# A change to a kernel

A Trainium2 kernel in raw Bass. Each change is traced through the code before it is run; then its result is given, and at the end why.

## The inputs

From the reference program:

~~~python
D_MODEL = 1024
BATCH = 1
SEQ = 128
DEPTH = 2
DEC_BATCH = 1
DEC_SEQ = 256
PAST_LEN = 128
GRID_W = 64
A_WIDTH = D_MODEL // 4
B_WIDTH = D_MODEL // 4
C_WIDTH = D_MODEL // 2
MIX_WIDTH = A_WIDTH + B_WIDTH + C_WIDTH
N_HEADS_ATTN = 8
HEAD_DIM = C_WIDTH // N_HEADS_ATTN
POOL_WINDOWS = (2, 4, 8, 16)
N_POOL_GROUPS = 4
POOL_GROUP_C = B_WIDTH // N_POOL_GROUPS
NA_ROWS_MAX = 8
NA_COLS = 16
NA_QB = NA_COLS
NA_KB = 2 * NA_COLS
PEER_HEADS = 8
PEER_KEYS = 128
PEER_EXPERTS = PEER_KEYS * PEER_KEYS
PEER_TOPK = 16
PEER_QDIM = 256
PEER_HALF = PEER_QDIM // 2
PEER_CHUNK = 128
IN_COLS = 3 * A_WIDTH + B_WIDTH + 3 * C_WIDTH
IN_SPLITS = [A_WIDTH, 2 * A_WIDTH, 3 * A_WIDTH, 3 * A_WIDTH + B_WIDTH,
             3 * A_WIDTH + B_WIDTH + C_WIDTH, 3 * A_WIDTH + B_WIDTH + 2 * C_WIDTH]
N_MOD = 6
EPS = 1e-6
NEG_INF = -1e30
kernel_name = 'hybrid_conv_pool_natten_peer_diffusion_step'
_drawn_inputs = setup_inputs
def setup_inputs(seed: int = 0) -> dict:
    key = jax.random.key(seed)
    ks = jax.random.split(key, 21)
    nrm = jax.random.normal
    f32 = jnp.float32
    D = D_MODEL
    return {
        'x_prompt': nrm(ks[0], (BATCH, SEQ, D), f32),
        'x_sample': nrm(ks[1], (DEC_BATCH, DEC_SEQ, D), f32),
        'c': nrm(ks[2], (DEC_BATCH, D), f32),
        'cache_k': nrm(ks[3], (DEC_BATCH, DEPTH, N_HEADS_ATTN, PAST_LEN, HEAD_DIM), f32),
        'cache_v': nrm(ks[4], (DEC_BATCH, DEPTH, N_HEADS_ATTN, PAST_LEN, HEAD_DIM), f32),
        'c_ctx': nrm(ks[5], (D,), f32),
        'norm1_g': 1.0 + 0.1 * nrm(ks[6], (DEPTH, D), f32),
        'norm2_g': 1.0 + 0.1 * nrm(ks[7], (DEPTH, D), f32),
        'w_ada': nrm(ks[8], (DEPTH, D, N_MOD * D), f32) * (0.5 * D ** -0.5),
        'b_ada': 0.02 * nrm(ks[9], (DEPTH, N_MOD * D), f32),
        'w_in': nrm(ks[10], (DEPTH, D, IN_COLS), f32) * D ** -0.5,
        'conv_w': nrm(ks[11], (DEPTH, 3, A_WIDTH), f32) * 3 ** -0.5,
        'pool_w': nrm(ks[12], (DEPTH, N_POOL_GROUPS, POOL_GROUP_C, POOL_GROUP_C), f32) * POOL_GROUP_C ** -0.5,
        'pool_scale': 1.0 + 0.1 * nrm(ks[13], (DEPTH, B_WIDTH), f32),
        'rpb': 0.1 * nrm(ks[14], (DEPTH, N_HEADS_ATTN, 2 * NA_ROWS_MAX - 1, 2 * NA_COLS - 1), f32),
        'w_out': nrm(ks[15], (DEPTH, MIX_WIDTH, D), f32) * MIX_WIDTH ** -0.5,
        'peer_wq': nrm(ks[16], (DEPTH, D, PEER_HEADS * PEER_QDIM), f32) * D ** -0.5,
        'peer_subkeys': nrm(ks[17], (DEPTH, PEER_HEADS, 2, PEER_KEYS, PEER_HALF), f32) * PEER_HALF ** -0.5,
        'peer_u': nrm(ks[18], (DEPTH, PEER_EXPERTS, D), f32) * D ** -0.5,
        'peer_v': nrm(ks[19], (DEPTH, PEER_EXPERTS, D), f32) * 0.5,
        'final_g': 1.0 + 0.1 * nrm(ks[20], (D,), f32),
    }
def setup_inputs(seed=0):
    import zlib
    import numpy as np
    out = dict(_drawn_inputs(seed))
    spreads = {}
    factors = {'rpb': 7.575}
    for name, (base, spread) in spreads.items():
        noise = np.random.default_rng([zlib.crc32(name.encode()), seed]).standard_normal(out[name].shape)
        drawn = base * np.exp(spread * noise) if base else spread * noise
        out[name] = __import__('jax').numpy.asarray(drawn.astype(out[name].dtype))
    for name, factor in factors.items():
        out[name] = (out[name] * factor).astype(out[name].dtype)
    return out
~~~

## The kernel

This version passes the check below. Parts that the changes do not touch are left out, as marked.

~~~python
from contextlib import ExitStack
import numpy as np
import concourse.bass as bass
from concourse import mybir
F32 = mybir.dt.float32
F32R = mybir.dt.float32r
U32 = mybir.dt.uint32
BF16 = mybir.dt.bfloat16
ALU = mybir.AluOpType
ACT = mybir.ActivationFunctionType
AX = mybir.AxisListType
P = 128
D = 1024
KC = D // P
DEPTH = 2
TCTX, TLAT = 128, 256
T = TCTX + TLAT
TB = T // P
SEGS = ((0, TCTX), (TCTX, T))
EPS = 1e-6
WCOLS = 256
AW = D // 4
CW = D // 2
NH, HD = 8, 64
SCALE = HD ** -0.5
GRID = 64
ROWS = TLAT // GRID
NCOLS = 16
DR, DC = 15, 31
TPW = 2 * GRID - 1
KEYS = TLAT + 128
PAD = 8
PW = T + 4 * PAD
SEG_AT = (PAD, TCTX + 3 * PAD)
PH, TOPK, NK = 8, 16, 128
HP = 2 * PH
NB = NK
G = 4
NG = NB // G
NEG = -3.0e38
ROW_ADA, ROW_G1, ROW_G2, ROW_PS, ROW_CONV, ROW_FG, NROWS = 0, 48, 56, 64, 66, 72, 80
SH1, SC1, GT1, SH2, SC2, GT2 = (KC * i for i in range(6))
C_ID, C_ONE, C_IOTA, C_FLIP, C_MASK, C_RCNT = 0, 128, 256, 384, 512, 576
NCONST = C_RCNT + 2 * T
# ... lines 45 to 50 left out
W_PER = W_SK0 + 2
WR = 4
U_PER = NB // 2
V_PER = 2 * NG
SP_OUT0, SP_WQ0 = 2 * N_IN, 2 * (N_IN + N_OUT)
N_SPLIT = SP_WQ0 + 2 * N_WQ
assert W_PER % WR == 0 and U_PER % WR == 0 and V_PER % WR == 0
FILLS = (W_PER + U_PER + V_PER) // WR
ADA_TURN = 18
OUT_AHEAD = 21
TOPK_STEPS, GATE_STEPS = 16, 16
EXP_STEP = 11
PIECES = 8
ALONE = NB - 8
ROUTE_STEPS = 15
BASE = 16512
class Signal:
    def __init__(self, nc, ctx, name, per, credit=0):
        self.sem = ctx.enter_context(nc.semaphore(name))
        self.per, self.credit = per, credit
    def at(self, l, k):
        return l * self.per + (self.credit + k)
class Chain:
    def __init__(self, eng, sig, base, per):
        self.eng, self.sem, self.base, self.per, self.n = eng, sig.sem, base, per, 0
    def then(self, ins, passed=None):
        self.n += 1
        ins.then_inc(self.sem, 1)
        self.eng.wait_ge(self.sem, self.base + self.n)
        if passed is not None:
            self.eng.sem_inc(passed.sem, 1)
    def close(self):
        assert self.n == self.per, (self.n, self.per)
def build(nc, x_prompt, x_sample, c, cache_k, cache_v, c_ctx, norm1_g, norm2_g, w_ada, b_ada, w_in, conv_w,
# ... lines 85 to 87 left out
    place = [BASE]
    def at(name, shape, dtype=F32, offset=None):
        size = (2 if dtype == BF16 else 4) * int(np.prod(shape[1:]))
        if offset is None:
            offset = place[0]
            place[0] += -(-size // 32) * 32
        assert offset + size <= nc.sbuf_usable_end, (name, offset + size)
        return nc.alloc_sbuf_tensor_at(name, list(shape), dtype, offset=offset)
# ... lines 96 to 100 left out
    vecs = at("vecs", [P, NROWS])
    silu_c = at("silu_c", [P, KC, 32])
    mods = at("mods", [P, 6 * KC, 2])
    gs = at("gs", [P, 2, KC, 2])
# ... lines 105 to 128 left out
    norm_t = at("norm_t", [P, 3, T])
# ... lines 130 to 168 left out
    ps = ctx.enter_context(nc.psum_tensor([P, 8, 512], F32))
    tab_dram = nc.dram_tensor("bias_scratch", (NH * DR, TPW), F32)
    gate_dram = nc.dram_tensor("gate_scratch", (NK, P, T), F32).ap()
    act_dram = nc.dram_tensor("act_scratch", (NB, P, T), F32).ap()
# ... lines 173 to 179 left out
    def S(name, per, credit=0):
        return Signal(nc, ctx, name, per, credit)
# ... lines 182 to 189 left out
    vec_tr = S("vec_tr", 1, credit=1)
    vec_rdy = S("vec_rdy", 1)
    w_ld = [S(f"w_ld{i}", 16 * FILLS) for i in range(WR)]
    mix_ld = S("mix_ld", 16)
    iota_rdy = S("iota_rdy", 0)
    w_used = S("w_used", W_PER)
    sq_rdy = S("sq_rdy", 2 * KC)
    sum_mm = S("sum_mm", 2)
    var_rdy = S("var_rdy", 2)
    std_rdy = S("std_rdy", 2)
    xn_rdy = S("xn_rdy", 2 * 4)
    h_rdy = S("h_rdy", 2 * 4)
    norm_ch = S("norm_ch", 2 * 5)
    ada_evac = S("ada_evac", 2)
    ada_tr = S("ada_tr", 2)
    mods_rdy = S("mods_rdy", 2)
    mods_ch = S("mods_ch", 2)
    sh_rdy = S("sh_rdy", 3 * 4)
    sl_rdy = S("sl_rdy", 3 * 4)
    ch_rdy = S("ch_rdy", N_SPLIT)
    cl_rdy = S("cl_rdy", N_SPLIT)
    pj_mm = S("pj_mm", 22)
    pj_evac = S("pj_evac", 22, credit=2)
    kc_mm = S("kc_mm", 1)
    kc_evac = S("kc_evac", 1)
# ... lines 215 to 229 left out
    NU = 3 * NH
# ... lines 231 to 255 left out
    NQ = T // 4
# ... lines 257 to 262 left out
    ut_mm = S("ut_mm", 2 * NB)
# ... lines 264 to 273 left out
    NV = 2 * NB
# ... lines 275 to 288 left out
    block = ctx.enter_context(nc.Block())
    def seg_cols(v):
        return slice(SEGS[v][0], SEGS[v][1])
    def ada_tile(slot):
        return wring[:, slot].rearrange("p k n -> p (k n)").rearrange("p (k n) -> p k n", k=KC // 2)
    def split_tile(M):
        if M < SP_OUT0:
            return W_IN0 + M // 2
        if M < SP_WQ0:
            return W_OUT0 + (M - SP_OUT0) // 2
        return W_WQ0 + (M - SP_WQ0) // 2
    def split_source(M):
        return wring[:, split_tile(M) % WR, :, (M % 2) * P:(M % 2 + 1) * P]
    def unit(n):
        head, b = divmod(n, 3)
        return head, b, (3 if b else 1), slice(b * P, (b + 1) * P)
    def s_bank(n):
        return (0, 1, 6)[n % 3]
    def output_units(eng, unit_step):
        with eng.Fori(0, NG // 2 - 1) as i:
            for n in range(4 * G):
                unit_step(i, n, False)
        for n in range(4 * G):
            unit_step(NG // 2 - 1, n, True)
    @block.sync
    def _(sp):
# ... lines 315 to 320 left out
        with sp.Fori(0, DEPTH) as l:
# ... lines 322 to 326 left out
            sp.dma_start(vec_nat[ROW_CONV:ROW_CONV + 6], conv_w[l].rearrange("w (k p) -> (w k) p", p=P)) \
              .then_inc(vec_ld.sem, 16)
            sp.dma_start(vec_nat[ROW_FG:ROW_FG + 8], final_g.rearrange("(k p) -> k p", p=P)) \
              .then_inc(vec_ld.sem, 16)
            for n in range(W_PER):
                for first, count, ada in ((0, N_ADA1, 0), (W_ADA2, N_ADA2, N_ADA1)):
                    if first <= n < first + count:
                        cols, half = divmod(n - first + ada, 2)
                        tile = w_ada[l, half * (D // 2):(half + 1) * (D // 2)].rearrange(
                            "(k p) n -> p k n", p=P)[:, :, cols * 512:(cols + 1) * 512]
                        dst = ada_tile(n % WR)
                for first, count, src in ((W_IN0, N_IN, w_in), (W_OUT0, N_OUT, w_out), (W_WQ0, N_WQ, peer_wq)):
                    if first <= n < first + count:
                        tile = src[l].rearrange("(k p) n -> p k n", p=P)[:, :, (n - first) * WCOLS:
                                                                         (n - first + 1) * WCOLS]
                        dst = wring[:, n % WR]
                if n >= W_SK0:
                    tile = peer_subkeys[l].rearrange("h q k d -> k (h q) d")[:, (n - W_SK0) * 8:
                                                                             (n - W_SK0 + 1) * 8]
                    dst = wring[:, n % WR].rearrange("p k n -> p (k n)")[:, 0:8 * P] \
                        .rearrange("p (s d) -> p s d", s=8)
                if n < WR:
                    sp.wait_ge(vlo_rdy.sem, vlo_rdy.at(l, G * (n + 1 - WR)))
                else:
                    sp.wait_ge(w_used.sem, w_used.at(l, n + 1 - WR))
                sp.dma_start(dst, tile).then_inc(w_ld[n % WR].sem, 16)
            def load_u(n, slot):
                sp.dma_start(wring[:, slot].rearrange("p k n -> p (k n)").rearrange("p (b d) -> p b d", b=2),
                             peer_u[l, bass.ds(n * (2 * P), 2 * P)].rearrange("(b p) d -> p b d", b=2)) \
                  .then_inc(w_ld[slot].sem, 16)
            def store_gates(tb, piece):
                keys = slice(piece * (NK // PIECES), (piece + 1) * (NK // PIECES))
                sp.dma_start(gate_dram[keys, :, bass.ds(tb * P, P)].rearrange("a b t -> b a t"), g_all[:, keys]) \
                  .then_inc(g_st.sem, 16)
            for n in range(WR):
                sp.wait_ge(w_used.sem, w_used.at(l, W_PER + n + 1 - WR))
                load_u(n, n)
            def more_u(i, gates_of=None, piece=0):
                for s in range(WR):
                    sp.wait_ge(ut_mm.sem, ut_mm.at(l, 0) + (i * (4 * WR) + 4 * (s + 1 - WR)))
                    load_u(i * WR + s, s)
                    if gates_of is not None:
                        store_gates(gates_of, piece + s)
            more_u(1)
            more_u(2)
            with sp.Fori(0, TB) as tb:
                more_u(tb * 4 + 3)
                more_u(tb * 4 + 4)
                sp.wait_ge(gq_evac.sem, gq_evac.at(l, 0) + (tb + 1) * (NQ // TB))
                more_u(tb * 4 + 5, tb, 0)
                more_u(tb * 4 + 6, tb, WR)
            more_u(4 * TB + 3)
            def load_ga(g, buf):
                for dst, src in ((gate2, gate_dram), (act2, act_dram)):
                    sp.dma_start(dst[:, buf], src[bass.ds(g * G, G)].rearrange("b e t -> e b t")) \
                      .then_inc(ga_ld[buf].sem, 16)
            def load_v(g, half, slot):
                sp.dma_start(wring[:, slot].rearrange("p k n -> p (k n)").rearrange("p (b d) -> p b d", b=G),
                             peer_v[l, bass.ds(g * (G * P), G * P), half * 512:(half + 1) * 512]
                             .rearrange("(b p) d -> p b d", b=G)).then_inc(w_ld[slot].sem, 16)
# ... lines 387 to 390 left out
            load_ga(1, 1)
            for n in range(WR):
                sp.wait_ge(ut_mm.sem, ut_mm.at(l, 2 * NB + 4 * (n + 1 - WR)))
                load_v(n // 2, n % 2, n)
            sp.wait_ge(act_st.sem, act_st.at(l, 16 * NB))
            sp.sem_inc(sp_passed.sem, 1)
            def group_loads(g, n, ga=True):
                if ga:
                    sp.wait_ge(w32_rdy.sem, l * NB + (g - 1) * G)
                    load_ga(g, n)
                for half in range(2):
                    slot = 2 * n + half
                    sp.wait_ge(vlo_rdy.sem, l * NV + (g * (2 * G) + (G * (half - 3) + vlo_rdy.credit)))
                    load_v(g, half, slot)
# ... lines 405 to 412 left out
    def _(pool):
        pool.sem_inc(act_free.sem, act_free.credit)
        nc.gpsimd.memset(silu_c[:], 0.0).then_inc(zero_rdy.sem, 1)
        with pool.Fori(0, DEPTH) as l:
# ... lines 417 to 450 left out
            nc.gpsimd.tensor_tensor(bias_v, bias_v, colmask.unsqueeze(1).to_broadcast([P, 2 * NH * ROWS, GRID]),
                                    ALU.add).then_inc(bias_rdy.sem, 1)
            pool.wait_ge(pj_evac.sem, pj_evac.at(l, 22))
            pool.sem_inc(pool_passed.sem, 1)
# ... lines 455 to 462 left out
            def store_acts(first, last):
                with pool.Fori(first // 2, last // 2) as i:
                    for b in range(2):
                        pool.wait_ge(gelu_rdy.sem, l * NB + (i * 2 + (b + 1 + gelu_rdy.credit)))
                        pool.sem_inc(pool_passed.sem, 1)
                        pool.dma_start(act_dram[i * 2 + b], act_h[:, b]).then_inc(act_st.sem, 16)
                        pool.wait_ge(act_st.sem, (l * NB + (i * 2 + (b + 1))) * 16)
                        pool.sem_inc(act_free.sem, 1)
# ... lines 471 to 476 left out
    def _(pe):
        for sig in (vec_tr, gq_mm, h_mm, v_mm):
            pe.sem_inc(sig.sem, sig.credit)
        def sums(N, blocks):
            for k in blocks:
                pe.wait_ge(sq_rdy.sem, N * KC + (k + 1))
                last = nc.tensor.matmul(ps[:, 5, 0:T], ones, h[:, k], start=(k == 0), stop=(k == KC - 1))
                if k == KC - 1:
                    last.then_inc(sum_mm.sem, 1)
# ... lines 486 to 494 left out
        with pe.Fori(0, DEPTH) as l:
# ... lines 496 to 500 left out
            def tile_in(n):
                pe.wait_ge(w_ld[n % WR].sem, w_ld[n % WR].at(l, 16 * (n // WR + 1)))
                return wring[:, n % WR]
            def modulation(n, t, banks):
                tile_in(n)
                w = ada_tile(n % WR)
                cols, half = divmod(t, 2)
                out = slice((cols % 4) * P, (cols % 4 + 1) * P)
                for k in range(KC // 2):
                    for j in range(4):
                        last = nc.tensor.matmul(ps[32 * j:32 * j + 32, banks[cols // 4], out],
                                                silu_c[:, half * (KC // 2) + k], w[:, k, j * P:(j + 1) * P],
                                                start=(half == 0 and k == 0),
                                                stop=(half == 1 and k == KC // 2 - 1))
                last.then_inc(w_used.sem, 1)
            def modulation_turned(part_, banks):
                pe.wait_ge(ada_evac.sem, ada_evac.at(l, part_ + 1))
                for i, bank in enumerate(banks):
                    for k in range(4):
                        at_ = (4 * i + k) * P
                        last = nc.tensor.transpose(ps[:, bank, k * P:(k + 1) * P], mod_raw[:, at_:at_ + P], ident)
                last.then_inc(ada_tr.sem, 1)
            for n in range(N_ADA1):
                modulation(n, n, (6,))
            modulation_turned(0, (6,))
            def columns_split(M):
                pe.wait_ge(cl_rdy.sem, cl_rdy.at(l, M + 1))
                if M % 2:
                    pe.sem_inc(w_used.sem, 1)
            def column_blocks(first, count, mm, evac, moving, after=None):
                for m in range(count):
                    columns_split(first + m)
                    pe.wait_ge(evac.sem, evac.at(l, m - 1))
                    for k in range(KC):
                        if m == 0 and k % 2 == 0:
                            pe.wait_ge(sl_rdy.sem, sl_rdy.at(l, 4 * moving + k // 2 + 1))
                        for n, (w, hx) in enumerate(((u_hi, h_lo), (u_hi, h_hi), (u_lo, h_hi))):
                            last = nc.tensor.matmul(ps[:, m % 2, 0:T], w[:, m % 2, k], hx[:, k],
                                                    start=(k == 0 and n == 0), stop=(k == KC - 1 and n == 2))
                    last.then_inc(mm.sem, 1)
                    if after is not None:
                        after(m)
            column_blocks(0, 16, pj_mm, pj_evac, 0)
            for n in range(2):
                columns_split(16 + 2 * n)
                columns_split(17 + 2 * n)
                for tb in range(TB):
                    m = 16 + n * TB + tb
                    cols = slice(tb * P, (tb + 1) * P)
                    out = ps[:, m % 2, 0:WCOLS].rearrange("p (b n) -> p b n", b=2)
                    pe.wait_ge(pj_evac.sem, pj_evac.at(l, m - 1))
                    for k in range(KC):
                        for i, (hx, w) in enumerate(((h_lo, u_hi), (h_hi, u_hi), (h_hi, u_lo))):
                            last = nc.tensor.matmul(out, hx[:, k, cols], w[:, :, k],
                                                    start=(k == 0 and i == 0), stop=(k == KC - 1 and i == 2))
                    last.then_inc(pj_mm.sem, 1)
            pe.wait_ge(pj_evac.sem, pj_evac.at(l, 16))
            pe.wait_ge(std_rdy.sem, std_rdy.at(l, 1))
            for k in range(4):
                last = nc.tensor.transpose(ps[:, 5, k * P:(k + 1) * P], kT[:, k, 0:P], ident)
            last.then_inc(kc_mm.sem, 1)
            pe.wait_ge(cache_ld.sem, cache_ld.at(l, 32))
            pe.wait_ge(mods_rdy.sem, mods_rdy.at(l, 1))
            for k in range(4):
                last = nc.tensor.transpose(ps[:, 6, k * P:(k + 1) * P], cK[:, k * P:(k + 1) * P], ident)
            last.then_inc(ck_mm.sem, 1)
            pe.wait_ge(poolw_ld.sem, poolw_ld.at(l, 64))
            pe.wait_ge(vec_rdy.sem, vec_rdy.at(l, 1))
            pe.wait_ge(pd_rdy.sem, pd_rdy.at(l, 1))
            for b, bank in enumerate((4, 7)):
# ... lines 571 to 576 left out
            def scores(n):
# ... lines 578 to 582 left out
                if b == 0:
                    nc.tensor.matmul(ps[:, bank, 0:P], q, kT[rows, head // 2, 0:TCTX], start=True, stop=True) \
                        .then_inc(s_mm.sem, 1)
                else:
                    nc.tensor.matmul(ps[:, bank, 0:TLAT], flip, bias[:, b - 1, head], start=True, stop=False)
                    nc.tensor.matmul(ps[:, bank, 0:TLAT], q, kT[rows, head // 2, TCTX:T], start=False, stop=True)
# ... lines 589 to 593 left out
            for n in range(NU + 1):
                if n + 2 < NU:
                    scores(n + 2)
                if n < N_ADA2:
                    modulation(W_ADA2 + n, n, (4, 7))
                if n == ADA_TURN:
                    modulation_turned(1, (4, 7))
# ... lines 601 to 634 left out
            def route_scores(tb):
                for n in range(4):
                    if tb:
                        pe.wait_ge(sc_evac.sem, sc_evac.at(l, 4 * (tb - 1) + n + 1))
                    for k in range(4):
                        hp = 4 * n + k
                        last = nc.tensor.matmul(ps[:, n, k * P:(k + 1) * P], pq[:, hp, tb * P:(tb + 1) * P],
                                                skT[:, hp], start=True, stop=True)
                    last.then_inc(sc_mm.sem, 1)
# ... lines 644 to 647 left out
            def hidden_step(jb, s, transpose=True):
                J = l * NB + (jb * 8 + s)
                if transpose:
                    slot, b = ((s + 1) // 2) % WR, (s + 1) % 2
                    if b == 0:
                        pe.wait_ge(w_ld[slot].sem, (l * FILLS + (jb + (W_PER // WR + (s + 1) // 8 + 1))) * 16)
                    rows = wring[:, slot].rearrange("p k n -> p (k n)")
                    for hh in range(2):
                        pe.wait_ge(ulo_rdy.sem, 2 * J + (hh + 3))
                        for k in range(4):
                            at_ = b * D + (4 * hh + k) * P
                            last = nc.tensor.transpose(ps[:, 3 + hh, k * P:(k + 1) * P], rows[:, at_:at_ + P], ident)
                        last.then_inc(ut_mm.sem, 1)
                if s >= 0:
                    pe.wait_ge(ulo_rdy.sem, 2 * J + (2 + ulo_rdy.credit))
# ... lines 663 to 670 left out
            with pe.Fori(0, TB) as tb:
# ... lines 672 to 677 left out
                with pe.Fori(0, GATE_STEPS // 8) as i:
                    for s in range(8):
                        hidden_step(tb * 4 + (i + 2), s)
                        for a in range(2):
                            Q = (l * TB + tb) * (P // 4) + (i * 16 + (2 * s + a))
# ... lines 683 to 694 left out
            def unit_step(i, n, last_units):
                M = l * NV + (i * (4 * G) + n)
# ... lines 697 to 704 left out
                for tb in range(TB):
                    cols = slice(tb * P, (tb + 1) * P)
                    for k, (w, v) in enumerate(((w_hi, v_lo), (w_hi, v_hi), (w_lo, v_hi))):
                        last = nc.tensor.matmul(ps[:, bank + tb], w[:, group * G + b, cols], v[:, n % 4],
                                                start=(b == 0 and k == 0), stop=(b == G - 1 and k == 2))
                last.then_inc(v_mm.sem, 1)
            pe.wait_ge(gq_evac.sem, gq_evac.at(l, NQ))
            pe.wait_ge(pk_evac.sem, pk_evac.at(l, TB))
            pe.sem_inc(pe_passed.sem, 1)
            output_units(pe, unit_step)
            for k in range(KC):
                pe.wait_ge(ac_evac.sem, ac_evac.at(l, 2 * NG))
                pe.wait_ge(xa_evac.sem, xa_evac.at(l, k - 1))
                for tb in range(TB):
                    last = nc.tensor.transpose(ps[:, k % 2, tb * P:(tb + 1) * P], acc[:, tb, k * P:(k + 1) * P],
                                               ident)
                last.then_inc(xa_mm.sem, 1)
        sums(2 * DEPTH, range(KC))
        pe.wait_ge(h_rdy.sem, 4 * (2 * DEPTH + 1))
        for n in range(2 * TB):
            tb, half = divmod(n, 2)
            bank = (0, 1, 2, 3, 4, 6)[n]
            for k in range(4):
                last = nc.tensor.transpose(ps[:, bank, k * P:(k + 1) * P], h[:, half * 4 + k, tb * P:(tb + 1) * P],
                                           ident)
            last.then_inc(fo_mm.sem, 1)
    @block.scalar
    def _(act):
        for sig in (pj_evac, exp_rdy, t_evac, o_evac, pq_evac, s_next, gq_evac, gelu_rdy):
            act.sem_inc(sig.sem, sig.credit)
        def squares(x_in, l, rise, blocks=range(KC)):
            for k in blocks:
                act.wait_ge(x_in.sem, x_in.at(l, rise + k + 1))
                nc.scalar.activation(h[:, k], x[:, k], ACT.Square).then_inc(sq_rdy.sem, 1)
        def root(N):
            act.wait_ge(var_rdy.sem, N + 1)
            nc.scalar.activation(norm_t[:, 1], norm_t[:, 0], ACT.Sqrt).then_inc(std_rdy.sem, 1)
        def high(l, i, src, pair):
            blocks = slice(2 * pair, 2 * pair + 2)
            nc.scalar.copy(h_hi[:, blocks], src[:, blocks]).then_inc(sh_rdy.sem, 1)
        def columns_high(l, M):
            n = split_tile(M)
            act.wait_ge(w_ld[n % WR].sem, w_ld[n % WR].at(l, 16 * (n // WR + 1)))
            nc.scalar.copy(u_hi[:, M % 2], split_source(M)).then_inc(ch_rdy.sem, 1)
        def norm(N, l, which):
            if which is not None:
                act.wait_ge(mods_rdy.sem, mods_rdy.at(l, which + 1))
            for k in range(KC):
                if k % 2 == 0:
                    act.wait_ge(xn_rdy.sem, N * 4 + (k // 2 + 1))
                if which is None:
                    last = nc.scalar.activation(h[:, k], h[:, k], ACT.Copy, scale=vecs[:, ROW_FG + k:ROW_FG + k + 1])
                else:
                    shift = (SH1, SH2)[which]
                    for v in range(2):
                        last = nc.scalar.activation(h[:, k, seg_cols(v)], h[:, k, seg_cols(v)], ACT.Identity,
                                                    scale=gs[:, which, k, v:v + 1],
                                                    bias=mods[:, shift + k, v:v + 1])
                if k % 2:
                    last.then_inc(h_rdy.sem, 1)
                    if which is not None and k >= 3:
                        act.wait_ge(h_rdy.sem, h_rdy.at(l, 4 * which + k // 2))
                        high(l, 2 * which, h, k // 2 - 1)
            if which is not None:
                act.wait_ge(h_rdy.sem, h_rdy.at(l, 4 * which + 4))
                high(l, 2 * which, h, 3)
        for n in range(2 * TB):
            tb, half = divmod(n, 2)
            act.wait_ge(xi_mm.sem, n + 1)
            nc.scalar.copy(x[:, half * 4:half * 4 + 4, tb * P:(tb + 1) * P],
                           ps[:, n].rearrange("p (k t) -> p k t", t=P)).then_inc(xi_evac.sem, 1)
        act.wait_ge(c_tr.sem, 1)
        act.wait_ge(zero_rdy.sem, 1)
        nc.scalar.activation(silu_c[:, :, 0:2], ps[:, 7, 0:16].rearrange("p (v k) -> p k v", v=2), ACT.Silu) \
            .then_inc(silu_rdy.sem, 1)
        with act.Fori(0, DEPTH) as l:
            act.wait_ge(xi_evac.sem, 2 * TB)
            squares(xa_evac, l, -KC)
            act.wait_ge(vec_tr.sem, vec_tr.at(l, 1))
            nc.scalar.copy(vecs[:], ps[:, 7, 0:NROWS]).then_inc(vec_rdy.sem, 1)
            root(2 * l)
            act.wait_ge(w_used.sem, w_used.at(l, N_ADA1))
            nc.scalar.copy(mod_raw[:, 0:4 * P], ps[:, 6]).then_inc(ada_evac.sem, 1)
            columns_high(l, 0)
            columns_high(l, 1)
            norm(2 * l, l, 0)
            for m in range(22):
                act.wait_ge(pj_mm.sem, pj_mm.at(l, m + 1))
# ... lines 793 to 795 left out
                elif m < 8:
                    if m == 6:
                        act.wait_ge(pad_rdy.sem, pad_rdy.at(l, 1))
                    for v in range(2):
                        w = SEGS[v][1] - SEGS[v][0]
                        last = nc.scalar.copy(pool_in[:, m - 6, SEG_AT[v]:SEG_AT[v] + w], src[:, seg_cols(v)])
                elif m < 12:
                    last = nc.scalar.activation(qT[:, m - 8], src, ACT.Copy, scale=SCALE)
                elif m < 16:
                    last = nc.scalar.copy(kT[:, m - 12], src)
                else:
                    n, tb = divmod(m - 16, TB)
                    last = nc.scalar.copy(vN[:, tb, n * WCOLS:(n + 1) * WCOLS], ps[:, m % 2, 0:WCOLS])
# ... lines 809 to 877 left out
            def hidden_step(jb, s, transpose=True, gelu=True):
                J = l * NB + (jb * 8 + s)
# ... lines 880 to 885 left out
                if transpose:
                    for hh in range(2):
                        act.wait_ge(ut_mm.sem, 2 * J + (hh + 3))
                        act.wait_ge(h_mm.sem, J + h_mm.credit)
                        nc.scalar.copy(u_hi[:, (s + 1) % 2, 4 * hh:4 * hh + 4],
                                       ps[:, 3 + hh].rearrange("p (k e) -> p k e", e=P)).then_inc(uhi_rdy.sem, 1)
            hidden_step(0, -1, gelu=False)
            def last_gelu(jb):
                act.wait_ge(h_mm.sem, l * NB + (jb * 8 + h_mm.credit))
                act.wait_ge(act_free.sem, l * NB + jb * 8)
                nc.scalar.activation(act_h[:, 1], ps[:, 6, 0:T], ACT.Gelu_apprx_tanh).then_inc(gelu_rdy.sem, 1)
            with act.Fori(0, TB) as tb:
# ... lines 898 to 908 left out
                with act.Fori(0, GATE_STEPS // 8) as i:
                    for s in range(8):
                        hidden_step(tb * 4 + (i + 2), s)
                        for a in range(2):
                            Q = (l * TB + tb) * (P // 4) + (i * 16 + (2 * s + a))
# ... lines 914 to 921 left out
            def v_hi_step(i, n, lap=0):
                M = l * NV + (i * (4 * G) + n)
                n = n % (4 * G)
                tile = n // G
                act.wait_ge(w_ld[tile].sem, (l * FILLS + (i + ((W_PER + U_PER) // WR + 1 + lap))) * 16)
                act.wait_ge(v_mm.sem, M + 1)
                nc.scalar.copy(v_hi[:, n % 4], wring[:, tile].rearrange("p k n -> p (k n)")
                               [:, (n % G) * 512:(n % G + 1) * 512]).then_inc(vhi_rdy.sem, 1)
            def w_hi_step(B, at_, p):
                act.wait_ge(w32_rdy.sem, l * NB + (B + 1))
                nc.scalar.copy(w_hi[:, at_], w32[:, p]).then_inc(whi_rdy.sem, 1)
# ... lines 933 to 939 left out
            def unit_step(i, n, last_units):
                if not (last_units and n >= 4 * G - 2):
                    v_hi_step(i, n + 2, (n + 2) // (4 * G))
                if n % 2 == 0 and not (last_units and n >= 2 * G):
                    b = n // 2 + G
                    w_hi_step(i * (2 * G) + b, b % (2 * G), b % 2)
            output_units(act, unit_step)
        squares(xa_evac, DEPTH, -KC)
        root(2 * DEPTH)
        norm(2 * DEPTH, None, None)
        for n in range(2 * TB):
            tb, half = divmod(n, 2)
            bank = (0, 1, 2, 3, 4, 6)[n]
            act.wait_ge(fo_mm.sem, n + 1)
            nc.scalar.copy(y_nat[:, tb, half * 512:(half + 1) * 512], ps[:, bank]).then_inc(fo_evac.sem, 1)
    @block.vector
    def _(dve):
        for sig in (xo_evac, ulo_rdy, vlo_rdy, ac_evac, xa_evac):
            dve.sem_inc(sig.sem, sig.credit)
        V = nc.vector
        def norm(N):
            ch = Chain(dve, norm_ch, N * 5, 5)
            var, std, r = norm_t[:, 0], norm_t[:, 1], norm_t[:, 2]
            dve.wait_ge(sum_mm.sem, N + 1)
            V.tensor_scalar(var, ps[:, 5, 0:T], 1.0 / D, EPS, ALU.mult, ALU.add).then_inc(var_rdy.sem, 1)
            dve.wait_ge(std_rdy.sem, N + 1)
            ch.then(V.reciprocal(r, std))
            ch.then(V.tensor_tensor(std, r, r, ALU.mult))
            ch.then(V.tensor_tensor(std, std, var, ALU.mult))
            ch.then(V.tensor_scalar(std, std, -0.5, 1.5, ALU.mult, ALU.add))
            ch.then(V.tensor_tensor(r, r, std, ALU.mult))
            ch.close()
            for k in range(0, KC, 2):
                V.tensor_tensor(h[:, k:k + 2], x[:, k:k + 2], r.unsqueeze(1).to_broadcast([P, 2, T]), ALU.mult) \
                    .then_inc(xn_rdy.sem, 1)
        def add_gated(gate_row, bank, k, evac):
            for v in range(2):
                last = V.scalar_tensor_tensor(x[:, k, seg_cols(v)], ps[:, bank, seg_cols(v)],
                                              mods[:, gate_row + k, v:v + 1], x[:, k, seg_cols(v)],
                                              ALU.mult, ALU.add)
            last.then_inc(evac.sem, 1)
        dve.wait_ge(const_ld.sem, 48)
        V.tensor_copy(iota4[:], iota.unsqueeze(2).to_broadcast([P, P, 4])).then_inc(iota_rdy.sem, 1)
        with dve.Fori(0, DEPTH) as l:
            norm(2 * l)
            def modulation(which, banks, scale, gain):
                dve.wait_ge(ada_tr.sem, ada_tr.at(l, which + 1))
                dve.wait_ge(vec_rdy.sem, vec_rdy.at(l, 1))
                ch = Chain(dve, mods_ch, mods_ch.at(l, which), 1)
                for i, bank in enumerate(banks):
                    rows = slice(16 * (which + i), 16 * (which + i + 1))
                    last = V.tensor_tensor(mods[:, rows], ps[:, bank].rearrange("p (j v) -> p j v", v=32)[:, :, 0:2],
                                           vecs[:, rows].unsqueeze(2).to_broadcast([P, 16, 2]), ALU.add)
                ch.then(last)
                ch.close()
                V.scalar_tensor_tensor(gs[:, which], mods[:, scale:scale + KC], 1.0,
                                       vecs[:, gain:gain + KC].unsqueeze(2).to_broadcast([P, KC, 2]),
                                       ALU.add, ALU.mult).then_inc(mods_rdy.sem, 1)
            modulation(0, (6,), SC1, ROW_G1)
            def low(i, src, pair):
                blocks = slice(2 * pair, 2 * pair + 2)
                dve.wait_ge(sh_rdy.sem, sh_rdy.at(l, 4 * i + pair + 1))
                V.tensor_tensor(h_lo[:, blocks], src[:, blocks], h_hi[:, blocks].bitcast(F32), ALU.subtract) \
                    .then_inc(sl_rdy.sem, 1)
            def columns_low(M):
                dve.wait_ge(ch_rdy.sem, ch_rdy.at(l, M + 1))
                V.tensor_tensor(u_lo[:, M % 2], split_source(M), u_hi[:, M % 2].bitcast(F32), ALU.subtract) \
                    .then_inc(cl_rdy.sem, 1)
            columns_low(0)
            columns_low(1)
            for pair in range(4):
                low(0, h, pair)
            for M in range(2, 10):
                columns_low(M)
            dve.wait_ge(pj_evac.sem, pj_evac.at(l, 6))
            ch = Chain(dve, conv_ch, conv_ch.at(l, 0), 4)
            ch.then(V.tensor_tensor(conv_u[:], branch[:, 4:6], branch[:, 0:2], ALU.mult))
            columns_low(10)
            def tap(w, b):
                return vecs[:, ROW_CONV + 2 * w + b:ROW_CONV + 2 * w + b + 1]
            for b in range(2):
                last = V.tensor_scalar(y[:, b], conv_u[:, b], tap(1, b), None, ALU.mult)
            ch.then(last)
            columns_low(11)
            for w, to, of in ((0, 1, 0), (2, 0, 1)):
                for b in range(2):
                    for lo, hi in SEGS:
                        n = hi - lo - 1
                        out = y[:, b, lo + to:lo + to + n]
                        last = V.scalar_tensor_tensor(out, conv_u[:, b, lo + of:lo + of + n], tap(w, b), out,
                                                      ALU.mult, ALU.add)
                ch.then(last)
                columns_low(12 if w == 0 else 13)
            ch.close()
            V.tensor_tensor(y[:, 0:2], y[:, 0:2], branch[:, 2:4], ALU.mult)
            dve.wait_ge(pj_evac.sem, pj_evac.at(l, 8))
            ch = Chain(dve, pool_ch, pool_ch.at(l, 0), 6)
            ch.then(V.tensor_tensor(pool_s[:, :, 1:PW], pool_in[:, :, 0:PW - 1], pool_in[:, :, 1:PW], ALU.add))
            columns_low(14)
            ch.then(V.tensor_tensor(pool_r[:, :, 2:PW - 1], pool_s[:, :, 1:PW - 2], pool_s[:, :, 3:PW], ALU.add))
            columns_low(15)
            ch.then(V.tensor_tensor(pool_s[:, 1, 4:PW - 3], pool_r[:, 1, 2:PW - 5], pool_r[:, 1, 6:PW - 1], ALU.add))
            ch.then(V.tensor_tensor(pool_r[64:P, 1, 8:PW - 7], pool_s[64:P, 1, 4:PW - 11], pool_s[64:P, 1, 12:PW - 3],
                                    ALU.add))
            columns_low(16)
            ch.then(V.tensor_copy(pool_s[64:P, :, PAD:PW - PAD], pool_r[64:P, :, PAD:PW - PAD]))
            dve.wait_ge(mix_ld.sem, mix_ld.at(l, 16))
            for v, (lo, hi) in enumerate(SEGS):
                cols = slice(SEG_AT[v], SEG_AT[v] + hi - lo)
                last = V.tensor_tensor(pool_d[:, :, lo:hi], pool_s[:, :, cols], rcnt[:, :, lo:hi], ALU.mult)
            ch.then(last)
            ch.close()
            columns_low(17)
            for v, (lo, hi) in enumerate(SEGS):
                cols = slice(SEG_AT[v], SEG_AT[v] + hi - lo)
                last = V.tensor_tensor(pool_d[:, :, lo:hi], pool_d[:, :, lo:hi], pool_in[:, :, cols], ALU.subtract)
            last.then_inc(pd_rdy.sem, 1)
            columns_low(18)
            columns_low(19)
            dve.wait_ge(pool_mm.sem, pool_mm.at(l, 1))
            for b, bank in enumerate((4, 7)):
                last = V.tensor_scalar(y[:, 2 + b], ps[:, bank, 0:T], vecs[:, ROW_PS + b:ROW_PS + b + 1], None,
                                       ALU.mult)
            last.then_inc(branch_rdy.sem, 1)
            ch = Chain(dve, att_ch, att_ch.at(l, 0), 2 * NU)
            for n in range(NU + 1):
                if n < NU:
                    head, b, _, _ = unit(n)
                    keys = P if b == 0 else KEYS
                    dve.wait_ge(s_mm.sem, s_mm.at(l, n + 1))
                    ch.then(V.reduce_max(stat[:, n % 3, 0:1], ps[:, s_bank(n), 0:keys], AX.X))
                    V.tensor_scalar(stat[:, n % 3, 1:2], stat[:, n % 3, 0:1], -1.0, None, ALU.mult) \
                        .then_inc(nmax_rdy.sem, 1)
                if n == ADA_TURN + 2:
                    modulation(1, (4, 7), SC2, ROW_G2)
                if n == 2:
                    low(1, y, 0)
# ... lines 1077 to 1079 left out
                if n == OUT_AHEAD:
                    columns_low(SP_OUT0)
                    columns_low(SP_OUT0 + 1)
                if n >= 1:
                    m = n - 1
                    keys = P if unit(m)[1] == 0 else KEYS
                    dve.wait_ge(exp_rdy.sem, exp_rdy.at(l, m + 1))
                    ch.then(V.reciprocal(stat[:, m % 3, 3:4], stat[:, m % 3, 2:3]))
                    V.tensor_scalar(pr[:, m % 3, 0:keys], pr[:, m % 3, 0:keys], stat[:, m % 3, 3:4], None,
                                    ALU.mult).then_inc(pr_rdy.sem, 1)
            ch.close()
            low(1, y, 3)
            for k in range(KC):
                dve.wait_ge(xo_mm.sem, xo_mm.at(l, k + 1))
                add_gated(GT1, k % 2, k, xo_evac)
                columns_low(SP_OUT0 + 2 + k)
            norm(2 * l + 1)
            for pair in range(4):
                low(2, h, pair)
            for M in range(SP_WQ0 + 2, N_SPLIT):
                columns_low(M)
            def hidden_step(jb, s):
                J = l * NB + (jb * 8 + s)
                for hh in range(2):
                    dve.wait_ge(uhi_rdy.sem, 2 * J + (hh + 3))
                    part_ = slice(4 * hh, 4 * hh + 4)
                    V.tensor_tensor(u_lo[:, (s + 1) % 2, part_], ps[:, 3 + hh].rearrange("p (k e) -> p k e", e=P),
                                    u_hi[:, (s + 1) % 2, part_].bitcast(F32), ALU.subtract) \
                        .then_inc(ulo_rdy.sem, 1)
            hidden_step(0, -1)
            with dve.Fori(0, TB) as tb:
                B = l * TB + tb
# ... lines 1112 to 1137 left out
                ch.then(V.tensor_tensor(cand, tops[:, :, 0].unsqueeze(3).to_broadcast([P, PH, TOPK, TOPK]),
                                        tops[:, :, 1].unsqueeze(2).to_broadcast([P, PH, TOPK, TOPK]), ALU.add))
                V.tensor_copy(top_i[:], top_iu[:])
                hidden_step(tb * 4, 5)
# ... lines 1142 to 1204 left out
                with dve.Fori(0, GATE_STEPS // 8) as i:
                    for s in range(8):
                        for a in range(2):
                            Q = B * (P // 4) + (i * 16 + (2 * s + a))
                            tok = bass.ds(i * 64 + (8 * s + 4 * a), 4)
                            def per_token(row):
                                return pickT[:, row, tok].unsqueeze(1).to_broadcast([P, P, 4])
# ... lines 1212 to 1223 left out
            def v_lo_step(i, n):
                M = l * NV + (i * (4 * G) + n)
                n = n % (4 * G)
                dve.wait_ge(vhi_rdy.sem, M + 1)
                V.tensor_tensor(v_lo[:, n % 4], wring[:, n // G].rearrange("p k n -> p (k n)")
                                [:, (n % G) * 512:(n % G + 1) * 512], v_hi[:, n % 4].bitcast(F32),
                                ALU.subtract).then_inc(vlo_rdy.sem, 1)
            def w_mult(B, buf, b, p):
                V.tensor_tensor(w32[:, p], act2[:, buf, b], gate2[:, buf, b], ALU.mult).then_inc(w32_rdy.sem, 1)
            def w_lo_step(B, at_, p):
                dve.wait_ge(whi_rdy.sem, l * NB + (B + 1))
                V.tensor_tensor(w_lo[:, at_], w32[:, p], w_hi[:, at_].bitcast(F32), ALU.subtract) \
                    .then_inc(wlo_rdy.sem, 1)
# ... lines 1237 to 1248 left out
            def add_sums(i, e):
                half = e % 2
                dve.wait_ge(v_mm.sem, l * NV + (i * (4 * G) + (G * (e + 1) + v_mm.credit)))
                dve.wait_ge(ac_evac.sem, l * (2 * NG) + (i * 4 + (e + 1)))
                for tb in range(TB):
                    cols = slice(half * 512, (half + 1) * 512)
                    last = V.tensor_tensor(acc[:, tb, cols], acc[:, tb, cols], ps[:, 3 * half + tb], ALU.add)
                last.then_inc(ac_evac.sem, 1)
            def unit_step(i, n, last_units):
                next_w = n % 2 == 0 and not (last_units and n >= 2 * G)
                b = n // 2 + G
                B = i * (2 * G) + b
                if next_w:
# ... lines 1262 to 1264 left out
                    w_mult(B, buf, b % G, b % 2)
                if not (last_units and n >= 4 * G - 2):
                    v_lo_step(i, n + 2)
                if next_w:
                    w_lo_step(B, b % (2 * G), b % 2)
                if n % G == 1 and n >= G:
                    add_sums(i, n // G - 1)
                if n == 4 * G - 1:
                    add_sums(i, 3)
            output_units(dve, unit_step)
            for k in range(KC):
                dve.wait_ge(xa_mm.sem, xa_mm.at(l, k + 1))
                add_gated(GT2, k % 2, k, xa_evac)
        norm(2 * DEPTH)
    ctx.close()
def constants():
    out = np.zeros((P, NCONST), np.float32)
    out[:, C_ID:C_ID + P] = np.eye(P)
    m = np.arange(P)
    out[m // GRID * GRID + GRID - 1 - m % GRID, C_FLIP + m] = 1.0
    out[:, C_ONE:C_ONE + P] = 1.0
    out[:, C_IOTA:C_IOTA + P] = np.arange(P)
    q = GRID - 1 - np.arange(P)[:, None] % GRID
    k = np.arange(GRID)[None, :]
    start = np.clip(q - NCOLS // 2, 0, GRID - NCOLS)
    out[:, C_MASK:C_MASK + GRID] = np.where((k >= start) & (k < start + NCOLS), 0.0, -1e30)
    for b in range(2):
        for half in range(2):
            w = 2 ** (2 * b + half + 1)
            for lo, hi in SEGS:
                t, n = np.arange(hi - lo), hi - lo
                count = np.clip(t + w - 1 - w // 2, 0, n - 1) - np.clip(t - w // 2, 0, n - 1) + 1
                out[64 * half:64 * half + 64, C_RCNT + b * T + lo:C_RCNT + b * T + hi] = 1.0 / count
    return out
INS = ["x_prompt", "x_sample", "c", "cache_k", "cache_v", "c_ctx", "norm1_g", "norm2_g", "w_ada", "b_ada",
       "w_in", "conv_w", "pool_w", "pool_scale", "rpb", "w_out", "peer_wq", "peer_subkeys", "peer_u",
       "peer_v", "final_g"]
OUTS = [(1, TCTX, D), (1, TLAT, D), (1, DEPTH, NH, TCTX, HD), (1, DEPTH, NH, TCTX, HD)]
def kernel(**inputs):
# ... lines 1304 to 1309 left out
    for name in INS + ["consts"]:
        a = _np.ascontiguousarray(constants() if name == "consts" else inputs[name])
        arrays[f"in_{name}_dram"] = a
        args.append(nc.dram_tensor(f"in_{name}_dram", a.shape, _mybir.dt.from_np(a.dtype), kind="ExternalInput").ap())
    for i, shape in enumerate(OUTS):
        args.append(nc.dram_tensor(f"out_{i}_dram", shape, F32, kind="ExternalOutput").ap())
# ... lines 1316 to 1319 left out
~~~

## The check

Each version is built for the chip and then run in the instruction-level simulator with its race detector on. The run must end, and the outputs must be finite and agree with the reference within bounds. A version can fail by a data race, a semaphore race, a deadlock, NaN or inf, wrong values, a read of memory that it has not written, or a refusal by the build. The simulator fills memory that was never written with NaN and refuses most reads of bytes that still belong to an earlier tile. The race detector takes semaphore waits and drains, with what follows from them, as order. Queue order serves between TensorE's matmuls and transposes, except in the row-tile case below; on another engine it does not order a compute instruction's write after an earlier compute instruction's read, whatever the distance. It also counts as data races, when nothing orders them, two engines on one PSUM bank and 32-partition quadrant, reads included; two matmuls from different row tiles of one tiling mode into one bank and quadrant; and two Pool instructions in which different Q7 cores both read or both write the same 16 partitions, the cores being counted from each operand's start partition. A wait on an engine's compute instruction covers its earlier compute instructions. Most reads of SBUF or PSUM bytes last written under another tensor's name are refused, padding included.

## Change 1, to the kernel above

~~~diff
--- before.py
+++ after.py
@@ -199,6 +199,7 @@
     std_rdy = S("std_rdy", 2)
     xn_rdy = S("xn_rdy", 2 * 4)
     h_rdy = S("h_rdy", 2 * 4)
+    hv_rdy = S("hv_rdy", 2 * 4)
     norm_ch = S("norm_ch", 2 * 5)
     ada_evac = S("ada_evac", 2)
     ada_tr = S("ada_tr", 2)
@@ -366,6 +367,7 @@
                     sp.wait_ge(ut_mm.sem, ut_mm.at(l, 0) + (i * (4 * WR) + 4 * (s + 1 - WR)))
                     load_u(i * WR + s, s)
                     if gates_of is not None:
+                        sp.wait_ge(ut_mm.sem, ut_mm.at(l, 0) + (i * (4 * WR) + 4 * (s + 1 - WR) + 2))
                         store_gates(gates_of, piece + s)
             more_u(1)
             more_u(2)
@@ -555,7 +557,7 @@
                                                     start=(k == 0 and i == 0), stop=(k == KC - 1 and i == 2))
                     last.then_inc(pj_mm.sem, 1)
             pe.wait_ge(pj_evac.sem, pj_evac.at(l, 16))
-            pe.wait_ge(std_rdy.sem, std_rdy.at(l, 1))
+            pe.wait_ge(xn_rdy.sem, xn_rdy.at(l, 1))
             for k in range(4):
                 last = nc.tensor.transpose(ps[:, 5, k * P:(k + 1) * P], kT[:, k, 0:P], ident)
             last.then_inc(kc_mm.sem, 1)
@@ -721,6 +723,7 @@
                 last.then_inc(xa_mm.sem, 1)
         sums(2 * DEPTH, range(KC))
         pe.wait_ge(h_rdy.sem, 4 * (2 * DEPTH + 1))
+        pe.wait_ge(hv_rdy.sem, 4 * (2 * DEPTH + 1))
         for n in range(2 * TB):
             tb, half = divmod(n, 2)
             bank = (0, 1, 2, 3, 4, 6)[n]
@@ -749,9 +752,9 @@
         def norm(N, l, which):
             if which is not None:
                 act.wait_ge(mods_rdy.sem, mods_rdy.at(l, which + 1))
-            for k in range(KC):
-                if k % 2 == 0:
-                    act.wait_ge(xn_rdy.sem, N * 4 + (k // 2 + 1))
+            for pair in range(4):
+                k = 2 * pair
+                act.wait_ge(xn_rdy.sem, N * 4 + (pair + 1))
                 if which is None:
                     last = nc.scalar.activation(h[:, k], h[:, k], ACT.Copy, scale=vecs[:, ROW_FG + k:ROW_FG + k + 1])
                 else:
@@ -760,14 +763,11 @@
                         last = nc.scalar.activation(h[:, k, seg_cols(v)], h[:, k, seg_cols(v)], ACT.Identity,
                                                     scale=gs[:, which, k, v:v + 1],
                                                     bias=mods[:, shift + k, v:v + 1])
-                if k % 2:
-                    last.then_inc(h_rdy.sem, 1)
-                    if which is not None and k >= 3:
-                        act.wait_ge(h_rdy.sem, h_rdy.at(l, 4 * which + k // 2))
-                        high(l, 2 * which, h, k // 2 - 1)
-            if which is not None:
-                act.wait_ge(h_rdy.sem, h_rdy.at(l, 4 * which + 4))
-                high(l, 2 * which, h, 3)
+                last.then_inc(h_rdy.sem, 1)
+                if which is not None:
+                    act.wait_ge(h_rdy.sem, N * 4 + (pair + 1))
+                    act.wait_ge(hv_rdy.sem, N * 4 + (pair + 1))
+                    high(l, 2 * which, h, pair)
         for n in range(2 * TB):
             tb, half = divmod(n, 2)
             act.wait_ge(xi_mm.sem, n + 1)
@@ -957,21 +957,41 @@
         for sig in (xo_evac, ulo_rdy, vlo_rdy, ac_evac, xa_evac):
             dve.sem_inc(sig.sem, sig.credit)
         V = nc.vector
-        def norm(N):
+        def norm(N, which, before=None):
             ch = Chain(dve, norm_ch, N * 5, 5)
-            var, std, r = norm_t[:, 0], norm_t[:, 1], norm_t[:, 2]
+            var, t, r = norm_t[:, 0], norm_t[:, 1], norm_t[:, 2]
             dve.wait_ge(sum_mm.sem, N + 1)
             V.tensor_scalar(var, ps[:, 5, 0:T], 1.0 / D, EPS, ALU.mult, ALU.add).then_inc(var_rdy.sem, 1)
             dve.wait_ge(std_rdy.sem, N + 1)
-            ch.then(V.reciprocal(r, std))
-            ch.then(V.tensor_tensor(std, r, r, ALU.mult))
-            ch.then(V.tensor_tensor(std, std, var, ALU.mult))
-            ch.then(V.tensor_scalar(std, std, -0.5, 1.5, ALU.mult, ALU.add))
-            ch.then(V.tensor_tensor(r, r, std, ALU.mult))
+            ch.then(V.reciprocal(r, t))
+            ch.then(V.tensor_tensor(t, r, r, ALU.mult))
+            ch.then(V.tensor_tensor(t, t, var, ALU.mult))
+            ch.then(V.tensor_scalar(t, t, -0.5, 1.5, ALU.mult, ALU.add))
+            ch.then(V.tensor_tensor(r, r, t, ALU.mult))
             ch.close()
-            for k in range(0, KC, 2):
+            def gains(pair):
+                k = 2 * pair + 1
+                dve.wait_ge(xn_rdy.sem, N * 4 + (pair + 1))
+                if which is None:
+                    last = V.tensor_scalar(h[:, k], h[:, k], vecs[:, ROW_FG + k:ROW_FG + k + 1], None, ALU.mult)
+                else:
+                    dve.wait_ge(mods_rdy.sem, N + 1)
+                    shift = (SH1, SH2)[which]
+                    for v in range(2):
+                        last = V.tensor_scalar(h[:, k, seg_cols(v)], h[:, k, seg_cols(v)], gs[:, which, k, v:v + 1],
+                                               mods[:, shift + k, v:v + 1], ALU.mult, ALU.add)
+                last.then_inc(hv_rdy.sem, 1)
+            for pair in range(4):
+                k = 2 * pair
                 V.tensor_tensor(h[:, k:k + 2], x[:, k:k + 2], r.unsqueeze(1).to_broadcast([P, 2, T]), ALU.mult) \
                     .then_inc(xn_rdy.sem, 1)
+                if before is None and pair >= 1:
+                    gains(pair - 1)
+            if before is not None:
+                before()
+                for pair in range(3):
+                    gains(pair)
+            gains(3)
         def add_gated(gate_row, bank, k, evac):
             for v in range(2):
                 last = V.scalar_tensor_tensor(x[:, k, seg_cols(v)], ps[:, bank, seg_cols(v)],
@@ -981,7 +1001,6 @@
         dve.wait_ge(const_ld.sem, 48)
         V.tensor_copy(iota4[:], iota.unsqueeze(2).to_broadcast([P, P, 4])).then_inc(iota_rdy.sem, 1)
         with dve.Fori(0, DEPTH) as l:
-            norm(2 * l)
             def modulation(which, banks, scale, gain):
                 dve.wait_ge(ada_tr.sem, ada_tr.at(l, which + 1))
                 dve.wait_ge(vec_rdy.sem, vec_rdy.at(l, 1))
@@ -995,7 +1014,6 @@
                 V.scalar_tensor_tensor(gs[:, which], mods[:, scale:scale + KC], 1.0,
                                        vecs[:, gain:gain + KC].unsqueeze(2).to_broadcast([P, KC, 2]),
                                        ALU.add, ALU.mult).then_inc(mods_rdy.sem, 1)
-            modulation(0, (6,), SC1, ROW_G1)
             def low(i, src, pair):
                 blocks = slice(2 * pair, 2 * pair + 2)
                 dve.wait_ge(sh_rdy.sem, sh_rdy.at(l, 4 * i + pair + 1))
@@ -1005,8 +1023,11 @@
                 dve.wait_ge(ch_rdy.sem, ch_rdy.at(l, M + 1))
                 V.tensor_tensor(u_lo[:, M % 2], split_source(M), u_hi[:, M % 2].bitcast(F32), ALU.subtract) \
                     .then_inc(cl_rdy.sem, 1)
-            columns_low(0)
-            columns_low(1)
+            def ahead():
+                modulation(0, (6,), SC1, ROW_G1)
+                columns_low(0)
+                columns_low(1)
+            norm(2 * l, 0, before=ahead)
             for pair in range(4):
                 low(0, h, pair)
             for M in range(2, 10):
@@ -1093,7 +1114,7 @@
                 dve.wait_ge(xo_mm.sem, xo_mm.at(l, k + 1))
                 add_gated(GT1, k % 2, k, xo_evac)
                 columns_low(SP_OUT0 + 2 + k)
-            norm(2 * l + 1)
+            norm(2 * l + 1, 1)
             for pair in range(4):
                 low(2, h, pair)
             for M in range(SP_WQ0 + 2, N_SPLIT):
@@ -1275,7 +1296,7 @@
             for k in range(KC):
                 dve.wait_ge(xa_mm.sem, xa_mm.at(l, k + 1))
                 add_gated(GT2, k % 2, k, xa_evac)
-        norm(2 * DEPTH)
+        norm(2 * DEPTH, None)
     ctx.close()
 def constants():
     out = np.zeros((P, NCONST), np.float32)
~~~

### Trace

1. The diff, hunk by hunk.
   - `hv_rdy = S("hv_rdy", 2 * 4)`: a new semaphore.
   - sync, `more_u`: a `ut_mm` wait, two higher than the load's, before `store_gates`.
   - PE, before the `kc_mm` transposes into bank 5: `std_rdy.at(l, 1)` becomes `xn_rdy.at(l, 1)`.
   - PE, final transposes: an added `hv_rdy` wait at `4 * (2 * DEPTH + 1)`.
   - ScalarE `norm`: only even `k`; `h_rdy` once per pair; `high` of the same pair after `h_rdy` and `hv_rdy`.
   - VectorE `norm`: gains `which` and `before`, renames `std` to `t`, and adds `gains` for odd `k` on `h`.
   - VectorE call sites: `modulation(0)` and `columns_low(0)`, `(1)` move into `ahead`, run inside `norm(2 * l, 0, ...)`; the other calls pass 1 and None.

2. Counts of `hv_rdy`. The printed increment is in `gains`, four per norm, once after each `last`. There are two norms per layer over two layers plus the final one, so 5 × 4 = 20. PE waits for 4 × 5 = 20. ScalarE waits `N * 4 + (pair + 1)`: N=0 gives 1 to 4, N=3 gives 13 to 16. `h_rdy` is incremented per pair too, so it also ends at 20. The old `h_rdy.at(l, 4 * which + ...)` is 8l + 4·which + ..., which equals 4N + ... with N = 2l + which. Compute instructions of one engine make all the increments of each of these two semaphores, so no wait can be met by a different set of increments.

3. Can the added sync wait hang? For tile n = 4i + s, the load waits for `ut_mm` at 16i + 4(s − 3), that is, tile n − 4 fully transposed. The store then waits two more: the first block of tile n − 3.
   - That tile was loaded three loads earlier on the same queue, so its data does not depend on this wait.
   - First trip, tb = 0, `more_u(5, 0, 0)`, s = 0: load at 68, store at 70. The last store of the trip is i = 6, s = 3: load 96, store 98.
   - After token block tb, the hidden steps have transposed blocks up to 32tb + 32, so `ut_mm` is 64tb + 66. The stores therefore already fell in the next block's top-k steps.
   - Sixteen such steps add 32, reaching 64tb + 98: exactly the last store's value, before the next gate steps.
   - Last trip, tb = 2: 128 + 98 = 226, below 2 · NB = 256.

4. Does anything in those sixteen steps wait for the gate stores? The waits on `g_st` are in left-out lines. The printed gate loops of PE and ScalarE start with `hidden_step(tb * 4 + (i + 2), s)` and come after the top-k part, whose sixteenth step raises `ut_mm` to 98. The printed ScalarE copy in that step itself waits for `ut_mm` at 2J + (hh + 3), so a store wait at 98 asks for no more than ScalarE needs to finish top-k. The next load after the last store waits 16(4tb + 7) − 12 = 64tb + 100, above 98, so the loads are not held back. No cycle appears in the printed lines.

5. Bank 5 under the new PE wait. Its earlier reader is `V.tensor_scalar(var, ps[:, 5, 0:T], ...)`. `xn_rdy.at(l, 1)` is 8l + 1, raised by the first multiply of `norm(2 * l)`, later than that read on the same engine; the wait covers the earlier instruction. The removed `std_rdy` wait also implied ScalarE's `root`, but `pj_evac.at(l, 16)` means sixteen evacuations that ScalarE issues after `root`. Nothing lost.

6. Does the split norm deadlock at the start of a layer? Queue orders:
   - VectorE: var, the five-step chain, four multiplies (xn 8l + 1 to 8l + 4), `modulation(0)`, `columns_low(0)`, `(1)`, then gains 0 to 3.
   - ScalarE: `root`, `mod_raw` copy, `columns_high(0)`, `(1)`, then `norm`.
   `modulation(0)` needs `ada_tr`, which needs `ada_evac` from the `mod_raw` copy, ahead of ScalarE's norm. `columns_low` needs `ch_rdy`, raised ahead of it too. ScalarE's `mods_rdy` wait needs 2l + 1, raised in `ahead`; gains wait for the same N + 1. VectorE waits for nothing from ScalarE's norm until `low`, after all gains. The old order of multiplies, modulation and columns is kept.

7. The other norms. For N = 2l + 1, `before` is None: multiply 0, multiply 1, gains 0, and so on to gains 3. Gains need `mods_rdy` at 2l + 2, raised by `modulation(1)` at n = 20 of the attention loop, earlier on VectorE. For N = 4, `which` is None and `vecs` is the scalar; VectorE has waited for `vec_rdy` in the loop's modulations.

8. Read-after-write in `gains`. VectorE's queue does not protect a dependent read: the Trainium skill's VectorE page says the DRAIN does not make it safe without a semaphore. `dve.wait_ge(xn_rdy.sem, N * 4 + (pair + 1))` orders the read of `h[:, k]` after its multiply. For N = 2l, `gs` and `mods` are written within `ahead`; the `mods_rdy` wait covers the `gs` write, and `ch.then(last)` the `mods` write.

9. Do ScalarE and VectorE clash on `h`? ScalarE touches `h[:, 2p]`, VectorE `h[:, 2p + 1]`: separate bytes. `high` reads both blocks after both waits. VectorE's `low` reads them after `sh_rdy`, which follows ScalarE's waits, and so also orders its own odd write.

10. Writes after reads on VectorE. Layer 1's modulation rewrites `mods` and `gs`, read by layer 0's gains. ScalarE waits for `hv_rdy` before `high`, and `low` waits for the resulting `sh_rdy`, so all four gains are known complete well before. The same path covers the next multiply or ScalarE square into `h`. Reads of `r` and `x` by the multiplies are covered by gains 3's `xn_rdy` wait before `norm_t` or `x` changes.

11. `high` now starts with pair 0 directly. Earlier readers of `h_hi` are VectorE's `low` subtractions, ahead of the `xn_rdy` multiplies on the same engine, and PE products of the previous projection or hidden stage. Reaching `xn_rdy` takes `sum_mm`, a PE matmul of the new norm; for N = 2l + 1 the sums depend on `xo_evac`, hence on the finished output projection. For the next layer they depend on `xa_evac`, after the hidden stage.

12. Legality. `gains` uses `tensor_scalar` with two [P, 1] fp32 pointers, the same dtype as the skill's VectorE page requires, all starting at partition 0. Multiply then add equals `scale * in + bias`; odd blocks use `shift + k` and `gs[..., k, ...]` with odd k, so every block is scaled once. No buffer is added. The total of semaphores cannot be formed, but it grows by one.

13. Weighing: no printed line leaves an access unordered or a wait unmet. The riskiest new access is VectorE's in-place write of odd `h` blocks that ScalarE then reads; it is closed by `act.wait_ge(hv_rdy.sem, N * 4 + (pair + 1))`. The remaining doubt is the left-out `g_st` waits against the store waits at 64tb + 98. The forecast is a pass.

Verdict before the run: it passes the check (chance of passing: 88 in 100).

### Result

The version passed the check.

## Why change 1 passed

A near version failed with a data race:

~~~text
RaceCondition: Single-core race (core 0)
READ(gs_57) without proper synchronization with prior op WRITE(gs_57) which is DVE instruction #13, but this READ is only synchronized with DVE instructions through #12.
Prior Instruction I-9160 : DVE TensorScalarPtr wait:S[mods_ch]>=R[DVE_tmp_9123] out=[dt.float32@gs_57_set:[[32, 128], [1, 16]]] in=[dt.float32@mods_56_set+16:[[96, 128], [1, 16]], 1, dt.float32@vecs_54_set+48:[[80, 128], [1, 8], [0, 2]]] op0=AluOpType.add reverse0=False op1=AluOpType.mult reverse1=False apply_transpose=False is_tensor_scalar_addr=False is_scalar_tensor_tensor=True is_tensor_tensor_scan=False negate_second_output=False  update:S[mods_rdy]++1
[cut]
~~~

From that version to this one:

~~~diff
--- before.py
+++ after.py
@@ -976,4 +976,5 @@
                     last = V.tensor_scalar(h[:, k], h[:, k], vecs[:, ROW_FG + k:ROW_FG + k + 1], None, ALU.mult)
                 else:
+                    dve.wait_ge(mods_rdy.sem, N + 1)
                     shift = (SH1, SH2)[which]
                     for v in range(2):
~~~

The easiest place to break was VectorE's new read of `gs` in `gains`, an operand that VectorE itself writes shortly before. `dve.wait_ge(mods_rdy.sem, N + 1)` keeps it right.

The near version lacks only that line. Its message names the write of `gs` that raises `mods_rdy` as DVE instruction #13, with order known only through #12. In the first layer the count fits: one `iota4` copy, the variance, five chain steps, four multiplies, the modulation add at #12, then `gs` at #13. `ch.then(last)` waits for #12, and the `xn_rdy` wait covers only multiplies. The `columns_low` waits on `ch_rdy` come from ScalarE copies that do not depend on `gs`. The reader is cut from the message; it is likely the first `tensor_scalar` of `gains(0)`. Before the change only ScalarE read `gs`, behind its own `mods_rdy` wait.

The deciding rule, that queue position on VectorE does not order a read after a write, comes from the message, and the skill's VectorE page agrees. That page also measured one intervening DVE op as removing the stale read; here two `columns_low` subtractions intervene, so harm on a chip is unclear and not run. The modulation that norm N uses raises `mods_rdy` to N + 1, for N = 0 to 3, so the wait is exact.

The trace in hindsight. The forecast was right. Step 8 decided it: it separates the `mods_rdy` wait, which covers the `gs` write, from `ch.then(last)`, which covers only `mods`. Step 13 ranks the odd `h` blocks as riskiest; the near run broke at `gs` instead, which step 8 had closed. Recounted: `hv_rdy` ends at 20; `ut_mm` stands at 64tb + 66 after a token block and reaches 64tb + 98 after sixteen steps. Step 4 rested on left-out `g_st` waits and top-k steps, and step 11 partly on left-out squares and hidden products. The pass settles both doubts for the checker: no deadlock from the later stores and no race on `h_hi`.

To carry over. When work moves from ScalarE to VectorE, check that each operand VectorE wrote itself is read behind a semaphore wait on that write, on a later VectorE compute instruction or on another engine's instruction that follows its own wait for the write, or behind an explicit drain; a chain wait on the instruction before it does not cover it.
